# A change to a kernel

A Trainium2 kernel in Tile. Each change is traced through the code before it is run; then its result is given, and at the end why.

## The inputs

From the reference program:

~~~python
D_MODEL = 1024
BATCH = 1
SEQ = 256
DEPTH = 2
GRID_W = 64
CTX_LEN = 256
HEAD_DIM = 64
NA_HEADS = 8
NA_WIN_R = 8
NA_WIN_C = 16
NA_QBLK_C = 16
NA_KBAND_C = 32
FN_GROUPS = 8
FN_GROUP_DIM = 64
WA_HEADS = 8
WA_KV_HEADS = 2
WA_WINDOW = 128
WA_BLOCK = 128
D_FF = 2816
N_BRANCH = 3
N_MOD = 9
ROPE_BASE = 10000.0
EPS = 1e-6
NEG_INF = -1e30
NA_W = NA_HEADS * HEAD_DIM
FN_W = FN_GROUPS * FN_GROUP_DIM
WA_QW = WA_HEADS * HEAD_DIM
WA_KVW = WA_KV_HEADS * HEAD_DIM
BRANCH_W = NA_W
O_NA_K = NA_W
O_NA_V = 2 * NA_W
O_FN = 3 * NA_W
O_WA_Q = O_FN + FN_W
O_WA_K = O_WA_Q + WA_QW
O_WA_V = O_WA_K + WA_KVW
O_GATE = O_WA_V + WA_KVW
P_IN = O_GATE + N_BRANCH * D_MODEL
kernel_name = "hybrid_natten_fnet_swa_prefix_dit"
_drawn_inputs = setup_inputs
def setup_inputs(seed: int = 0) -> dict:
    key = jax.random.key(seed)
    ks = jax.random.split(key, 19)
    D = D_MODEL
    def nrm(k, shape, scale):
        return jax.random.normal(k, shape, jnp.float32) * scale
    return {
        "x": nrm(ks[0], (BATCH, SEQ, D), 1.0),
        "c": nrm(ks[1], (BATCH, D), 1.0),
        "ctx": nrm(ks[2], (BATCH, CTX_LEN, D), 1.0),
        "c_ctx": nrm(ks[3], (D,), 1.0),
        "w_ada": nrm(ks[4], (DEPTH, D, N_MOD * D), D ** -0.5),
        "b_ada": nrm(ks[5], (DEPTH, N_MOD * D), 0.02),
        "g_ffn1": 1.0 + nrm(ks[6], (DEPTH, D), 0.02),
        "ffn1_w13": nrm(ks[7], (DEPTH, D, 2 * D_FF), D ** -0.5),
        "ffn1_w2": nrm(ks[8], (DEPTH, D_FF, D), D_FF ** -0.5),
        "g_mix": 1.0 + nrm(ks[9], (DEPTH, D), 0.02),
        "w_in": nrm(ks[10], (DEPTH, D, P_IN), D ** -0.5),
        "na_bias": nrm(ks[11], (DEPTH, NA_HEADS, 2 * NA_WIN_R - 1, 2 * NA_WIN_C - 1), 0.1),
        "wa_sink": nrm(ks[12], (DEPTH, WA_HEADS), 1.0),
        "w_br": nrm(ks[13], (DEPTH, N_BRANCH, BRANCH_W, D), BRANCH_W ** -0.5),
        "w_out": nrm(ks[14], (DEPTH, D, D), D ** -0.5),
        "g_ffn2": 1.0 + nrm(ks[15], (DEPTH, D), 0.02),
        "ffn2_w13": nrm(ks[16], (DEPTH, D, 2 * D_FF), D ** -0.5),
        "ffn2_w2": nrm(ks[17], (DEPTH, D_FF, D), D_FF ** -0.5),
        "g_final": 1.0 + nrm(ks[18], (D,), 0.02),
    }
def setup_inputs(seed=0):
    import zlib
    import numpy as np
    out = dict(_drawn_inputs(seed))
    spreads = {}
    factors = {'g_ffn1': 4.955,
     'g_mix': 5.431,
     'na_bias': 8.0,
     'wa_sink': 8.0,
     'g_ffn2': 5.591,
     'g_final': 2.904}
    for name, (base, spread) in spreads.items():
        noise = np.random.default_rng([zlib.crc32(name.encode()), seed]).standard_normal(out[name].shape)
        drawn = base * np.exp(spread * noise) if base else spread * noise
        out[name] = jnp.asarray(drawn.astype(out[name].dtype))
    for name, factor in factors.items():
        out[name] = (out[name] * factor).astype(out[name].dtype)
    return out
~~~

## The kernel

This version passes the check below.

~~~python
from contextlib import ExitStack
import numpy as np
import concourse.bass as bass
from concourse import mybir
F32 = mybir.dt.float32
F32R = mybir.dt.float32r
AF = mybir.ActivationFunctionType
ALU = mybir.AluOpType
PSUM = bass.MemoryType.PSUM
D = 1024
KD = D // 128
DEPTH = 2
NLAT = 256
NCTX = 256
NT = NLAT + NCTX
DFF = 2816
KH = DFF // 2 // 128
HD = 64
GRID_W = 64
ROWS = NLAT // GRID_W
WIN_R = 8
WIN_C = 16
WINDOW = 128
O_NA_Q, O_NA_K, O_NA_V, O_FN, O_WA_Q, O_WA_K, O_WA_V, O_GATE = (
    0, 512, 1024, 1536, 2048, 2560, 2688, 2816)
EPS = 1e-6
NEG = -1e30
SUB = 8
N_SUB = 424
N_ACT = 60
TAIL = 3
FOLD = (1, 2, 3)
EARLY_GATES = 6, 12
DUES = [[0.76, 0.237, 2.231, 2.747, 2.824, 1.036, 0.573, 0.572, 1, 7.458],
        [0.8, 0.9, 1.044, 1.349, 1.9, 0.994, 0.21, 0.494, 2, 5.963]]
class Weights:
    def __init__(self, nc, src, raw_p, w_p):
        self.nc, self.src, self.raw_p, self.w_p = nc, src, raw_p, w_p
        self.order, self.pos = [], 0
        self.loaded = self.n_hi = self.n_lo = 0
        self.raw, self.hi, self.lo = {}, {}, {}
        self.on_tile = None
        self.lo_engine = nc.vector
        self.ahead = 1
    def load_to(self, n):
        while self.loaded < min(n, N_SUB):
            t = self.raw_p.tile([128, SUB * 128], F32, tag="raw", name="raw")
            self.nc.sync.dma_start(out=t, in_=self.src[self.loaded])
            self.raw[self.loaded] = t
            self.loaded += 1
    def hi_to(self, n):
        while self.n_hi < min(n, N_SUB):
            i = self.n_hi
            self.load_to(i + 1)
            wh = self.w_p.tile([128, SUB * 128], F32R, tag="w", name="wh")
            self.nc.scalar.activation(out=wh, in_=self.raw[i], func=AF.Copy)
            self.hi[i] = wh
            self.n_hi += 1
    def lo_to(self, n):
        while self.n_lo < min(n, N_SUB):
            i = self.n_lo
            self.hi_to(i + 1)
            wl = self.w_p.tile([128, SUB * 128], F32R, tag="w", name="wl")
            self.lo_engine.tensor_tensor(out=wl, in0=self.raw.pop(i), in1=self.hi[i].bitcast(F32), op=ALU.subtract)
            self.lo[i] = wl
            self.n_lo += 1
    def align(self, n):
        while self.pos % n:
            self.next(None)
    def next(self, key, width=1):
        n, o = divmod(self.pos, SUB)
        assert o + width <= SUB
        if o == 0:
            self.hi.pop(n - 1, None)
            self.lo.pop(n - 1, None)
            self.lo_to(n + 1)
            self.hi_to(n + 1 + self.ahead)
            self.load_to(self.n_lo + 5)
        elif o == SUB // 2:
            self.lo_to(n + 1 + self.ahead)
        if self.on_tile and o % self.tile_step == 2:
            self.on_tile()
        self.order.append((key, width))
        self.pos += width
        s = slice(o * 128, (o + width) * 128)
        return self.hi[n][:, s], self.lo[n][:, s]
class Background:
    def __init__(self, em):
        self.em = em
        self.steps, self.at = [], 0
        self.done = {(0, 0), (0, 1)}
        self.loads, self.tiles, self.n_loaded = [], {}, 0
        for l in range(DEPTH):
            for g in range(9):
                if (l, g) in self.done:
                    continue
                nv = 2 if (l == 0 or g < 5) else 1
                for j in range(KD):
                    self.loads.append((l, g, j))
                    for v in range(nv):
                        self.steps.append((self._sum, (l, g, j, v, len(self.loads) - 1)))
                self.steps.append((self._fin, (l, g, nv)))
    def load_to(self, n):
        em = self.em
        while self.n_loaded < min(n, len(self.loads)):
            t = em.raw_p.tile([128, D], F32, tag="ada", name="ada", bufs=2)
            em.nc.sync.dma_start(out=t, in_=em.d["w_ada"][self.loads[self.n_loaded]])
            self.tiles[self.n_loaded] = t
            self.n_loaded += 1
    def _sum(self, l, g, j, v, i):
        self.load_to(i + 1)
        self.em.ada_sum(self.tiles[i], l, g, j, v)
        if self.steps[self.at][0] != self._sum or self.steps[self.at][1][4] != i:
            self.tiles.pop(i)
            self.load_to(i + 3)
        return True
    def _fin(self, l, g, nv):
        self.em.ada_finish(l, g, slice(0, nv), slice(0, KD))
        self.done.add((l, g))
    def step(self, n):
        while n > 0 and self.at < len(self.steps):
            f, a = self.steps[self.at]
            self.at += 1
            if f(*a):
                n -= 1
    def need(self, l, g):
        while (l, g) not in self.done:
            self.step(1)
class Norm:
    def __init__(self, em, l, g, n, ready=None):
        self.em, self.l, self.g, self.n, self.ready = em, l, g, n, ready
        self.r, self.sums, self.u, self.hn = {}, {}, {}, {}
        self.work, self.at, self.late = {}, 0, lambda: None
        vs = range(n // 256)
        self.order = [(v, k) for v in vs for k in range(KD)]
    def stage1(self, *vs):
        em, nc = self.em, self.em.nc
        ps = em.ps()
        n = 2 * len(vs)
        for i in range(n):
            s = slice(vs[0] * 256 + i * 128, vs[0] * 256 + (i + 1) * 128)
            nc.tensor.matmul(ps[:, i:i + 1], lhsT=em.ssq[:, s], rhs=em.mean, start=True, stop=em.sq7 is None)
            if em.sq7 is not None:
                nc.tensor.matmul(ps[:, i:i + 1], lhsT=em.sq7[:, s], rhs=em.mean, start=False, stop=True)
        t, r = em.small(), em.small()
        nc.vector.tensor_scalar(out=t[:, :n], in0=ps[:, :n], scalar1=EPS, scalar2=None, op0=ALU.add)
        nc.vector.reciprocal(out=r[:, :n], in_=t[:, :n])
        s = em.small()
        nc.scalar.activation(out=s[:, :n], in_=r[:, :n], func=AF.Sqrt)
        for i, v in enumerate(vs):
            self.sums[v] = s[:, 2 * i:2 * i + 2]
    def stage2(self, *vs):
        em = self.em
        ps = em.ps()
        for i, v in enumerate(vs):
            for j in range(2):
                c = slice(i * 256 + j * 128, i * 256 + (j + 1) * 128)
                em.nc.tensor.matmul(ps[:, c], lhsT=self.sums[v][:, j:j + 1].to_broadcast([128, 128]),
                                    rhs=em.ident, start=True, stop=True)
            self.r[v] = ps[:, i * 256:(i + 1) * 256]
    def _step(self, t):
        em, nc = self.em, self.em.nc
        sh, sc = em.mod[self.l, 3 * self.g], em.mod[self.l, 3 * self.g + 1]
        if t < len(self.order):
            v, k = self.order[t]
            s = slice(v * 256, (v + 1) * 256)
            if v == 0:
                self.u[k] = (em.act(), em.act())
            hs = em.tmp()[:, :256]
            nc.vector.scalar_tensor_tensor(out=hs, in0=self.r[v], scalar=sc[:, v, k:k + 1], in1=em.h[k][:, s],
                                           op0=ALU.mult, op1=ALU.mult)
            nc.scalar.activation(out=self.u[k][0][:, s], in_=hs, func=AF.Identity, bias=sh[:, v, k:k + 1])
            self.work[t] = hs
        if 0 <= t - 1 < len(self.order):
            v, k = self.order[t - 1]
            s = slice(v * 256, (v + 1) * 256)
            hi, lo = self.u[k]
            nc.vector.scalar_tensor_tensor(out=lo[:, s], in0=self.work.pop(t - 1), scalar=sh[:, v, k:k + 1],
                                           in1=hi[:, s].bitcast(F32), op0=ALU.add, op1=ALU.subtract)
    def _first(self, k):
        em, nc = self.em, self.em.nc
        hn, u32 = em.tmp(), em.tmp()
        nc.gpsimd.tensor_tensor(out=hn, in0=em.h[k], in1=self.first_r, op=ALU.mult)
        sh, sc = em.mod[self.l, 3 * self.g], em.mod[self.l, 3 * self.g + 1]
        hi, lo = self.u[k] = em.act(), em.act()
        for out in (hi, u32):
            for v in range(2):
                s = slice(v * 256, (v + 1) * 256)
                nc.scalar.activation(out=out[:, s], in_=hn[:, s], func=AF.Identity,
                                     scale=sc[:, v, k:k + 1], bias=sh[:, v, k:k + 1])
        self.late = lambda: (nc.vector if k % 2 else nc.gpsimd).tensor_tensor(
            out=lo, in0=u32, in1=hi.bitcast(F32), op=ALU.subtract)
    def chunks(self, k):
        if self.ready:
            while self.at < min(k + 2, KD):
                late = self.late
                self._first(self.at)
                late()
                self.at += 1
                if self.at + 1 < KD:
                    self.ready(self.at + 1)
            if self.at == KD:
                self.late()
                self.late = lambda: None
            return
        while self.at < min(k + 2, len(self.order) + 1):
            if self.at < len(self.order):
                v, c = self.order[self.at]
                self.em.bg.need(self.l, 3 * self.g + 1)
                if v not in self.r:
                    self.stage1(v)
                    self.stage2(v)
            self._step(self.at)
            self.at += 1
    def all(self):
        return [self.u[k] for k in range(KD)]
class Emit:
    def __init__(self, ctx, tc, d):
        self.tc, self.nc, self.d = tc, tc.nc, d
        pool = lambda name, bufs, **k: ctx.enter_context(tc.tile_pool(name=name, bufs=bufs, **k))
        self.const = pool("const", 1)
        self.act_p = pool("act", N_ACT)
        self.raw_p = pool("raw", 5)
        self.w_p = pool("w", 8)
        self.mod_p = pool("mod", 2)
        self.sm_p = pool("sm", 4)
        self.ps_p = pool("ps", 8, space=PSUM)
        self.W = Weights(self.nc, d["ws"], self.raw_p, self.w_p)
        self.mod = {}
    def ps(self):
        return self.ps_p.tile([128, 512], F32, tag="ps", name="ps")
    def act(self):
        return self.act_p.tile([128, NT], F32R, tag="act", name="act")
    def tmp(self):
        return self.act_p.tile([128, NT], F32, tag="act", name="tmp")
    def small(self, n=4):
        return self.sm_p.tile([128, n], F32, tag="sm", name="sm", bufs=16)
    def mm3(self, ps, w, x, start, stop):
        mm = self.nc.tensor.matmul
        mm(ps, lhsT=w[0], rhs=x[0], start=start, stop=False)
        mm(ps, lhsT=w[0], rhs=x[1], start=False, stop=False)
        mm(ps, lhsT=w[1], rhs=x[0], start=False, stop=stop)
    def split(self, src, dst, scale=None):
        nc = self.nc
        hi, lo = dst
        if scale is None:
            nc.scalar.activation(out=hi, in_=src, func=AF.Copy)
            nc.vector.tensor_tensor(out=lo, in0=src, in1=hi.bitcast(F32), op=ALU.subtract)
        else:
            nc.scalar.activation(out=hi, in_=src, func=AF.Copy, scale=scale)
            nc.vector.scalar_tensor_tensor(out=lo, in0=src, scalar=scale, in1=hi.bitcast(F32),
                                           op0=ALU.mult, op1=ALU.subtract)
    def ada_sum(self, w, l, g, j, v, half=None):
        if (l, g) not in self.mod:
            self.mod[l, g] = self.mod_p.tile([128, 2, KD], F32, tag=f"mod{g}", name=f"mod{g}")
        m = self.mod[l, g][:, v, j:j + 1]
        ks = slice(0, D) if half is None else slice(half * 512, half * 512 + 512)
        self.nc.vector.tensor_tensor_reduce(out=self.dump[:, ks], in0=w, in1=self.silu_row[:, v, ks], scale=1.0,
                                            scalar=m if half else 0.0, op0=ALU.mult, op1=ALU.add, accum_out=m)
    def ada_finish(self, l, g, vs, js, src=None):
        nc = self.nc
        m = self.mod[l, g][:, vs, js]
        b = self.b_ada[:, l, g, js][:, None, :].to_broadcast(list(m.shape))
        nc.vector.tensor_tensor(out=m, in0=m if src is None else src, in1=b, op=ALU.add)
        if g in (1, 4, 7):
            gain = self.gains[:, l, g // 3, js][:, None, :].to_broadcast(list(m.shape))
            nc.vector.scalar_tensor_tensor(out=m, in0=m, scalar=1.0, in1=gain, op0=ALU.add, op1=ALU.mult)
        elif g in (2, 8):
            nc.vector.tensor_scalar(out=m, in0=m, scalar1=0.5, scalar2=None, op0=ALU.mult)
    def first_loads(self, half):
        self.first_w["scale", half] = [self.tmp() for _ in range(KD)]
        for i, t in enumerate(self.first_w["scale", half]):
            self.nc.sync.dma_start(out=t, in_=self.d["w_ada_sc"][half, i])
        yield
        for k in range(half * 4, half * 4 + 4):
            self.first_w[k] = [self.tmp() for _ in range(2)]
            for i, t in enumerate(self.first_w[k]):
                self.nc.sync.dma_start(out=t, in_=self.d["w_ada"][0, 0, k, :, i * 512:i * 512 + 512])
            if k % 2:
                self.W.load_to(min(3, k // 2 + 1))
    def first_scale(self, half):
        nc = self.nc
        ps, row, pt = self.ps(), self.tmp(), self.ps()
        for i, w in enumerate(self.first_w.pop(("scale", half))):
            nc.tensor.matmul(ps[:2, :], lhsT=self.silu_c[:, i, :], rhs=w, start=i == 0, stop=i == KD - 1)
            if i % 2:
                yield
        nc.scalar.activation(out=row[:2, :], in_=ps[:2, :], func=AF.Copy)
        for j in range(4):
            nc.tensor.matmul(pt[:, 2 * j:2 * j + 2], lhsT=row[:2, j * 128:j * 128 + 128], rhs=self.ident[:2, :2],
                             start=True, stop=True)
        if half == 0:
            self.mod[0, 1] = self.mod_p.tile([128, 2, KD], F32, tag="mod1", name="mod1")
        self.ada_finish(0, 1, slice(0, 2), slice(half * 4, half * 4 + 4),
                        pt[:, :8].rearrange("p (j v) -> p v j", v=2))
    def first_shift(self, k):
        for half, w in enumerate(self.first_w.pop(k)):
            for v in range(2):
                self.ada_sum(w, 0, 0, k, v, half)
        self.ada_finish(0, 0, slice(0, 2), slice(k, k + 1))
    def setup(self):
        nc, d = self.nc, self.d
        c = self.const
        cin = c.tile([128, KD, 2], F32, name="cin")
        nc.sync.dma_start(out=cin, in_=d["c"])
        self.silu_c = c.tile([128, KD, 2], F32, name="silu_c")
        nc.scalar.activation(out=self.silu_c, in_=cin, func=AF.Silu)
        self.ident = c.tile([128, 128], F32, name="ident")
        nc.sync.dma_start(out=self.ident, in_=d["ident"])
        rows = [self.tmp() for _ in range(4)]
        for i, t in enumerate(rows):
            nc.sync.dma_start(out=t[:1, :], in_=d["c_row"][i:i + 1])
        self.b_ada = c.tile([128, DEPTH, 9, KD], F32, name="b_ada")
        nc.sync.dma_start(out=self.b_ada, in_=d["b_ada"])
        self.gains = c.tile([128, DEPTH, 3, KD], F32, name="gains")
        nc.sync.dma_start(out=self.gains, in_=d["gains"])
        self.first_w = {}
        loads = self.first_loads(0), self.first_loads(1)
        next(loads[0])
        self.h = [c.tile([128, NT], F32, name=f"h{k}") for k in range(KD)]
        for k in range(KD):
            nc.sync.dma_start(out=self.h[k], in_=d["h"][k])
        for _ in loads[0]:
            pass
        for _ in loads[1]:
            pass
        self.silu_row = c.tile([128, 2, D], F32, name="silu_row")
        self.dump = c.tile([128, D], mybir.dt.bfloat16, name="dump")
        self.bg = Background(self)
        self.mean = c.tile([128, 1], F32, name="mean")
        nc.vector.memset(self.mean, 1.0 / D)
        ones = c.tile([1, 128], F32, name="ones")
        nc.vector.memset(ones, 1.0)
        self.W.lo_engine = nc.gpsimd
        for i, t in enumerate(rows):
            ps = self.ps()
            nc.tensor.matmul(ps, lhsT=ones, rhs=t[:1, :], start=True, stop=True)
            nc.scalar.activation(out=self.silu_row[:, i // 2, i % 2 * 512:i % 2 * 512 + 512], in_=ps, func=AF.Silu)
        scale = self.first_scale(0)
        for _ in range(KD // 2):
            next(scale)
        for k in range(KD):
            self.stat(k, 0, NT, True)
        norm = Norm(self, 0, 0, NT, self.first_shift)
        next(scale, None)
        norm.stage1(0, 1)
        self.first_shift(0)
        self.W.hi_to(1)
        self.W.lo_to(1)
        norm.stage2(0, 1)
        norm.first_r = self.tmp()
        nc.scalar.activation(out=norm.first_r[:, :256], in_=norm.r[0], func=AF.Copy)
        nc.scalar.activation(out=norm.first_r[:, 256:], in_=norm.r[1], func=AF.Copy)
        self.first_shift(1)
        self.g_fin = c.tile([128, KD], F32, name="g_fin")
        self.cos = c.tile([128, NLAT], F32, name="cos")
        self.sin = c.tile([128, NLAT], F32, name="sin")
        self.masks = c.tile([128, 11, NLAT], F32, name="masks")
        nc.gpsimd.memset(self.masks[:, 10, :], 0.0)
        self.sink = c.tile([128, DEPTH, 4, 4], F32, name="sink")
        self.nsink = c.tile([128, DEPTH, 4, 4], F32, name="nsink")
        return norm
    def setup_mix(self):
        nc, d = self.nc, self.d
        nc.sync.dma_start(out=self.g_fin, in_=d["g_final"])
        nc.sync.dma_start(out=self.cos, in_=d["cos"])
        nc.sync.dma_start(out=self.sin, in_=d["sin"])
        nc.sync.dma_start(out=self.masks[:, 8:10, :], in_=d["wa_mask"])
        nc.sync.dma_start(out=self.sink, in_=d["sink"].partition_broadcast(128))
        yield
        nc.gpsimd.tensor_scalar(out=self.nsink, in0=self.sink, scalar1=-1.0, scalar2=None, op0=ALU.mult)
    def mix_loads(self, l):
        self.raw_dft = [self.tmp() for _ in range(2)]
        self.nc.sync.dma_start(out=self.raw_dft[0], in_=self.d["dft_n"])
        self.nc.sync.dma_start(out=self.raw_dft[1][:, :256], in_=self.d["dft_d"])
        self.na_bias_load(l, 0)
        self.na_bias_load(l, 1)
    def stat(self, j, lo, hi, first=False):
        nc = self.nc
        h = self.h[j][:, lo:hi]
        if j == 0:
            self.ssq, self.sq7 = self.tmp(), None
            nc.gpsimd.tensor_tensor(out=self.ssq[:, lo:hi], in0=h, in1=h, op=ALU.mult)
        elif j < KD - 1 or first:
            sq = self.tmp()[:, :hi - lo]
            if first:
                nc.scalar.activation(out=sq, in_=h, func=AF.Square)
            else:
                nc.gpsimd.tensor_tensor(out=sq, in0=h, in1=h, op=ALU.mult)
            add = nc.vector if first else nc.gpsimd
            add.tensor_tensor(out=self.ssq[:, lo:hi], in0=self.ssq[:, lo:hi], in1=sq, op=ALU.add)
        else:
            if self.sq7 is None:
                self.sq7 = self.tmp()
            nc.scalar.activation(out=self.sq7[:, lo:hi], in_=h, func=AF.Square)
    def add_to_h(self, ps, l, g, j, v):
        h = self.h[j][:, v * 256:(v + 1) * 256]
        self.nc.vector.scalar_tensor_tensor(out=h, in0=ps, scalar=self.mod[l, g][:, v, j:j + 1], in1=h,
                                            op0=ALU.mult, op1=ALU.add)
    def project_out(self, tiles, x, l, gate, n, nxt):
        kx = len(x)
        def group(j, lo, hi):
            ps = self.ps()
            for k in range(kx):
                w = self.W.next(tiles(j, k))
                self.mm3(ps[:, :hi - lo], w, (x[k][0][:, lo:hi], x[k][1][:, lo:hi]), k == 0, k == kx - 1)
            for v in range(lo // 256, hi // 256):
                self.add_to_h(ps[:, v * 256 - lo:(v + 1) * 256 - lo], l, gate, j, v)
            if nxt is not None:
                self.stat(j, lo, hi)
        tail = TAIL if nxt is not None and n == NT else 0
        for j in range(KD - tail):
            group(j, 0, n)
        for j in range(KD - tail, KD):
            group(j, 0, NLAT)
        if nxt is None:
            return
        if not tail:
            nxt.stage1(0)
            nxt.stage2(0)
        for i in range(tail):
            group(KD - tail + i, NLAT, NT)
            if i == 0:
                nxt.stage1(0)
            elif i == 1:
                nxt.stage2(0)
                nxt.chunks(3)
    def ffn(self, l, which, n, norm, nxt):
        nc, W = self.nc, self.W
        gate = 2 if which == 1 else 8
        w13, w2 = f"ffn{which}_w13", f"ffn{which}_w2"
        def swish(pa, pb):
            s = self.tmp()
            nc.scalar.activation(out=s[:, :n], in_=pa[:, :n], func=AF.Silu)
            nc.vector.tensor_tensor(out=s[:, :n], in0=s[:, :n], in1=pb[:, :n], op=ALU.mult)
            gh, gl = self.act(), self.act()
            self.split(s[:, :n], (gh[:, :n], gl[:, :n]))
            return gh, gl
        def first(passes):
            pss = [self.ps() for _ in range(4)]
            W.lo_engine = nc.gpsimd if norm.ready else nc.vector
            for vs in passes:
                lo, hi = 256 * vs[0], 256 * (vs[-1] + 1)
                for k in range(KD):
                    norm.chunks(vs[0] * KD + k + (not norm.ready))
                    if norm.ready:
                        if k == 0:
                            scale = self.first_scale(1)
                        for _ in range(2):
                            next(scale, None)
                    if vs == (0,) and n == NT:
                        if k == 2:
                            norm.stage1(1)
                        elif k == 4:
                            norm.stage2(1)
                    x = tuple(t[:, lo:hi] for t in norm.u[k])
                    for q in range(4):
                        w = W.next((w13, l, k * 128, (q % 2) * DFF + (q // 2) * 128))
                        self.mm3(pss[q][:, lo:hi], w, x, k == 0, k == KD - 1)
            W.lo_engine = nc.vector
            W.ahead = 2
            return [swish(pss[0], pss[1]), swish(pss[2], pss[3])]
        for half in range(2):
            g = []
            if half == 0:
                g = first([(0, 1)] if norm.ready else [(0,), (1,)] if n == NT else [(0,)])
                u = norm.all()
                ux = [(a[:, :n], b[:, :n]) for a, b in u]
            self.W.on_tile = lambda: self.bg.step(1)
            self.W.tile_step = 4 if l == 0 else 8
            for i in range(half * KH + len(g), (half + 1) * KH):
                pss = self.ps(), self.ps()
                for ab in range(2):
                    for k in range(KD):
                        w = W.next((w13, l, k * 128, ab * DFF + i * 128))
                        self.mm3(pss[ab][:, :n], w, ux[k], k == 0, k == KD - 1)
                g.append(swish(*pss))
            if half == 0:
                self.bg.need(l, gate)
            if half and which == 1:
                if l == 0:
                    self.mix_setup = self.setup_mix()
                    next(self.mix_setup)
                self.mix_loads(l)
            if half:
                self.W.on_tile = None
            self.project_out(lambda j, k: (w2, l, (half * KH + k) * 128, j * 128), g, l, gate, n,
                             nxt if half else None)
    def project_rows(self, l, u, col, lo, hi, before=None):
        pss = [self.ps() for _ in range(lo, hi, 128)]
        self.W.align(4)
        mm = self.nc.tensor.matmul
        for k in range(KD):
            if before:
                before(k)
            w = self.W.next(("w_in", l, k * 128, col), 4)
            for t, ps in enumerate(pss):
                s = slice(lo + t * 128, lo + (t + 1) * 128)
                mm(ps, lhsT=u[k][0][:, s], rhs=w[0], start=k == 0, stop=False)
                mm(ps, lhsT=u[k][0][:, s], rhs=w[1], start=False, stop=False)
                mm(ps, lhsT=u[k][1][:, s], rhs=w[0], start=False, stop=k == KD - 1)
        return pss
    def split_heads(self, ps):
        out = []
        for a in range(2):
            t = self.act()
            t4 = t.rearrange("p (h s d) -> p h s d", s=2, d=HD)
            src = ps[:, a * 256:(a + 1) * 256].rearrange("p (h d) -> p h d", d=HD)
            self.split(src, (t4[:, :, 0, :], t4[:, :, 1, :]))
            out.append(t)
        return out
    def fourier(self, l, norm, n):
        nc, d = self.nc, self.d
        raw = self.raw_dft
        def lat(k):
            norm.chunks(k)
            if k == 2:
                norm.stage1(1)
            elif k == 4:
                norm.stage2(1)
        def pairs(pss):
            out = []
            for ps in pss:
                t = (self.act(), self.act())
                self.split(ps, t)
                out.append(t)
            return out
        def folded(pss):
            t, a, b = self.tmp(), self.tmp(), self.tmp()
            nc.scalar.activation(out=t, in_=pss[1], func=AF.Copy)
            nc.vector.tensor_tensor(out=a, in0=pss[0], in1=t, op=ALU.add)
            nc.vector.tensor_tensor(out=b, in0=pss[0], in1=t, op=ALU.subtract)
            return a, b
        x = self.project_rows(l, norm.u, O_FN, 0, NLAT, lat)
        norm.chunks(KD + 1)
        parts, x = x, []
        def ctx(k):
            norm.chunks(KD + k)
            if k == 5:
                x.append(folded(parts))
        if n > NLAT:
            parts = self.project_rows(l, norm.u, O_FN, NLAT, n, ctx)
        else:
            norm.chunks(2 * KD)
        yield
        x.append(folded(parts))
        self.W.lo_engine = nc.vector
        yield
        x = [pairs(t) for t in x]
        yield
        dft, = pairs(raw[:1])
        bd = (self.act(), self.act())
        self.split(raw[1][:, :256], (bd[0][:, :256], bd[1][:, :256]))
        yield
        ys, out = [], []
        def along_tokens(fc):
            fs = slice(fc * 128, (fc + 1) * 128)
            pss = []
            for s in range(n // 256):
                ps = self.ps()
                for i, t in enumerate(x[s]):
                    c = slice(i * 256, (i + 1) * 256)
                    self.mm3(ps[:, c], (t[0][:, fs], t[1][:, fs]), (dft[0][:, c], dft[1][:, c]), True, True)
                pss.append(ps)
            ys.append([])
            for ps in pss:
                t = (self.act(), self.act())
                v = "p (c e k) -> p e c k"
                self.split(ps.rearrange("p (e c k) -> p e c k", e=2, c=2),
                           [a.rearrange(v, e=2, c=2) for a in t])
                ys[-1].append(t)
        def along_channels(fc):
            ps = self.ps()
            for s, y in enumerate(ys[fc]):
                for i in range(2):
                    b, c = slice(i * 128, (i + 1) * 128), slice(i * 256, (i + 1) * 256)
                    self.mm3(ps[:, s * 256:(s + 1) * 256], (bd[0][:, b], bd[1][:, b]),
                             (y[0][:, c], y[1][:, c]), i == 0, i == 1)
            ys[fc] = None
            f = self.act()[:, :n], self.act()[:, :n]
            self.split(ps[:, :n].rearrange("p (s e k) -> p s e k", e=2, k=128),
                       [a.rearrange("p (s k e) -> p s e k", e=2, k=128) for a in f])
            out.append(f)
        for fc in range(4):
            along_tokens(fc)
            if fc >= 2:
                along_channels(fc - 2)
        along_channels(2)
        along_channels(3)
        yield out
    def na_bias_load(self, l, p):
        self.nc.sync.dma_start(out=self.masks[:, p % 2 * 4:p % 2 * 4 + 4, :], in_=self.d["na_bias"][l, p])
    def attention(self, makers, fill):
        nc = self.nc
        blocks = []
        def scores(b, i):
            nk, k0 = len(b["kc"]) * 128, b["kc"][0] * 128
            hp, qt = divmod(i, 2)
            qs = slice(b["q0"] + qt * 128, b["q0"] + qt * 128 + 128)
            ps = self.ps()
            q, k, k_lo = b["q"][hp], b["k"][hp], b["k"][2 + hp]
            nc.tensor.matmul(ps[:, :nk], lhsT=q[:, qs], rhs=k[:, k0:k0 + nk], start=True, stop=False)
            nc.tensor.matmul(ps[:, :nk], lhsT=q[:, qs], rhs=k_lo[:, k0:k0 + nk], start=False, stop=True)
            return ps[:, :nk]
        def weights(b, i, ps):
            nk = len(b["kc"]) * 128
            e, nm = self.tmp(), b["nm"][:, i:i + 1]
            m = b["mask"][i]
            two = lambda t: t.rearrange("p (a k) -> p a k", k=NLAT)
            blocks = (self.masks[:, m:m + 1, :] if nk == NLAT else self.masks[:, m:11:10 - m, :])
            nc.vector.tensor_tensor_reduce(out=two(e[:, :nk]), in0=two(ps), in1=blocks, scale=-1.0,
                                           scalar=b["init"][i], op0=ALU.add, op1=ALU.min, accum_out=nm)
            nc.scalar.activation(out=e[:, :nk], in_=e[:, :nk], func=AF.Exp, scale=-1.0, bias=nm,
                                 accum_out=b["sum"][:, i:i + 1])
            if b["sink"] is not None:
                nc.scalar.activation(out=b["es"][:, i:i + 1], in_=b["sink"][:, i:i + 1], func=AF.Exp, bias=nm)
            b["p"].append(e)
        def normalise(b, i0, i1):
            nk = len(b["kc"]) * 128
            r, s = b["r"][:, i0:i1], b["sum"][:, i0:i1]
            if b["sink"] is not None:
                nc.vector.tensor_tensor(out=s, in0=s, in1=b["es"][:, i0:i1], op=ALU.add)
                yield
            nc.vector.reciprocal(out=r, in_=s)
            yield
            for i in range(i0, i1):
                e = b["p"][i][:, :nk]
                nc.vector.tensor_scalar(out=e, in0=e, scalar1=b["r"][:, i:i + 1], scalar2=None, op0=ALU.mult)
        def transposes(b, c):
            ps = self.ps()
            for i in range(4):
                nc.tensor.transpose(ps[:, i * 128:(i + 1) * 128], b["p"][i][:, c * 128:(c + 1) * 128], self.ident)
            t = (self.act(), self.act())
            nc.scalar.activation(out=t[0], in_=ps, func=AF.Copy)
            b["pt"][c] = (t, ps)
        def small_part(b, c):
            t, ps = b["pt"][c]
            nc.vector.tensor_tensor(out=t[1], in0=ps, in1=t[0].bitcast(F32), op=ALU.subtract)
        def values(b, c):
            n = len(b["kc"])
            if c == 0:
                b["ps"] = self.ps(), self.ps()
            t, _ = b["pt"].pop(c)
            for hp in range(2):
                cs = slice(hp * 256, hp * 256 + 256)
                v = b["v"](b["kc"][c], hp)
                for j in range(2):
                    nc.tensor.matmul(b["ps"][hp][:, :256], lhsT=v, rhs=t[j][:, cs],
                                     start=c == 0 and j == 0, stop=c == n - 1 and j == 1)
            if c == n - 1:
                b["t"] = self.tmp()
                for hp in range(2):
                    for j in range(2):
                        nc.scalar.activation(out=b["t"][hp * 64:hp * 64 + 64, j * 256:j * 256 + 256],
                                             in_=b["ps"][hp][j * 64:j * 64 + 64, :256], func=AF.Copy)
        def gather(b):
            add = nc.vector if b is blocks[-1] else nc.gpsimd
            t = b.pop("t")
            add.tensor_tensor(out=b["o"][:, b["q0"]:b["q0"] + 256], in0=t[:, :256], in1=t[:, 256:], op=ALU.add)
            b["left"]()
        def at(g, first, n):
            i, c = divmod(g - first, 4)
            if 0 <= i < len(makers):
                if n is None:
                    n = len(blocks[i]["kc"])
                if c < n:
                    return blocks[i], c
            return None
        for g in range(4 * len(makers) + 8):
            if g % 4 == 0 and g // 4 < len(makers):
                b = makers[g // 4]()
                for name in ("nm", "sum", "es", "r"):
                    b[name] = self.small()
                b["p"], b["pt"] = [], {}
                blocks.append(b)
            x = at(g, 0, 4)
            ps = scores(*x) if x else None
            norms = []
            for i in range(2):
                y = at(g, 3 + 2 * i, 1)
                if y:
                    norms.append(normalise(y[0], 2 * i, 2 * i + 2))
            def more():
                for y in norms:
                    next(y, None)
            more()
            y = at(g, 7, None)
            if y:
                small_part(*y)
            more()
            y = at(g, 6, None)
            if y:
                transposes(*y)
            for i in range(max(0, g // 4 - 4), len(blocks)):
                b = blocks[i]
                if g == 4 * i + 8 + len(b["kc"]) - 1 and "t" in b:
                    gather(b)
            more()
            if x:
                weights(*x, ps)
                if g % 4 == 3 and x[0]["after"]:
                    x[0]["after"]()
            y = at(g, 7, None)
            if y:
                values(*y)
            fill((g + 1) / 4)
        for b in blocks:
            if "t" in b:
                gather(b)
    def mix(self, l, norm, nxt):
        nc, W = self.nc, self.W
        ctxq = l < DEPTH - 1
        n = NT if ctxq else NLAT
        per = n // 256
        fourier = self.fourier(l, norm, n)
        next(fourier)
        u = norm.all()
        if l == 0:
            next(self.mix_setup, None)
        v_na = [self.split_heads(ps) for ps in self.project_rows(
            l, u, O_NA_V, 0, NT, lambda k: next(fourier) if k in FOLD else None)]
        res, pending, later, items, spare, clock = {}, [], [], [], [], [0]
        def project(name, cols, n, evac):
            ps = self.ps()
            for k in range(KD):
                w = W.next(("w_in", l, k * 128, cols))
                self.mm3(ps[:, :n], w, (u[k][0][:, :n], u[k][1][:, :n]), k == 0, k == KD - 1)
                if k == KD - 1:
                    pending.append([evac(name, ps, n), 0])
                yield
        def stack(name, hi, lo, n):
            a, b = self.act(), self.act()
            x, y = slice(0, 64), slice(64, 128)
            if "q" in name[0]:
                moves = (a, x, hi, x), (a, y, lo, x), (b, x, lo, y), (b, y, hi, y)
                res[name] = a, b
            else:
                c, d = self.act(), self.act()
                moves = ((a, x, hi, x), (a, y, hi, x), (b, x, hi, y), (b, y, hi, y),
                         (c, x, lo, x), (c, y, lo, x), (d, x, lo, y), (d, y, lo, y))
                res[name] = a, b, c, d
            for t, i, s, j in moves:
                nc.sync.dma_start(out=t[i, :n].bitcast(F32), in_=s[j, :n].bitcast(F32))
        def plain(scale):
            def evac(name, ps, n):
                hi, lo = self.act(), self.act()
                nc.scalar.activation(out=hi[:, :n], in_=ps[:, :n], func=AF.Copy, scale=scale)
                yield
                nc.vector.scalar_tensor_tensor(out=lo[:, :n], in0=ps[:, :n], scalar=scale,
                                               in1=hi[:, :n].bitcast(F32), op0=ALU.mult, op1=ALU.subtract)
                stack(name, hi, lo, n)
            return evac
        def rope(scale):
            def evac(name, ps, n):
                t, r = self.tmp()[:, :n], self.tmp()[:, :NLAT]
                nc.scalar.activation(out=t, in_=ps[:, :n], func=AF.Copy)
                for b in range(4):
                    o = 32 * (b ^ 1)
                    nc.sync.dma_start(out=r[32 * b:32 * b + 32], in_=t[o:o + 32, :NLAT])
                yield 2
                for x, y, z, op in ((t, t, self.cos, ALU.mult), (r, r, self.sin, ALU.mult), (t, t, r, ALU.add)):
                    nc.gpsimd.tensor_tensor(out=x[:, :NLAT], in0=y[:, :NLAT], in1=z, op=op)
                yield 1
                hi, lo = self.act(), self.act()
                nc.scalar.activation(out=hi[:, :n], in_=t, func=AF.Copy, scale=scale)
                yield
                nc.vector.scalar_tensor_tensor(out=lo[:, :n], in0=t, scalar=scale, in1=hi[:, :n].bitcast(F32),
                                               op0=ALU.mult, op1=ALU.subtract)
                stack(name, hi, lo, n)
            return evac
        def raw(name, ps, n):
            if not spare:
                t = self.tmp()
                spare.extend(t[:, i:i + n] for i in range(0, NT, n))
            t = spare.pop()
            nc.scalar.activation(out=t, in_=ps[:, :n], func=AF.Copy)
            res[name] = t
            yield
        def turn(name, ps, n):
            t = self.tmp()
            nc.scalar.activation(out=t, in_=ps, func=AF.Copy)
            yield
            pt = self.ps()
            for i in range(4):
                nc.tensor.transpose(pt[:, i * 128:(i + 1) * 128], t[:, i * 128:(i + 1) * 128], self.ident)
            yield
            res[name] = self.split_heads(pt)
        def push(due, name, cols, n, evac):
            items.append((due, project(name, cols, n, evac)))
        P = DUES[l]
        for p in range(4):
            due = max(0.0, P[0] * p - P[1])
            push(due, ("nk", p), O_NA_K + 128 * p, NT, plain(1.0))
            push(due, ("nq", p), O_NA_Q + 128 * p, n, plain(0.125))
        push(P[2], "wv", O_WA_V, NT, turn)
        push(P[3], ("wk", 0), O_WA_K, NT, rope(1.0))
        for p in range(4):
            push(P[4] + P[5] * p, ("wq", p), (O_WA_Q + p * 64, O_WA_Q + (p + 4) * 64), n, rope(0.125))
            if p:
                push(P[4] + P[5] * p + P[6], ("gate", p - 1), O_GATE + (p - 1) * D, n, raw)
        n_early = EARLY_GATES[l]
        for i in range(3, n_early):
            push(P[9] + P[7] * (i - 3), ("gate", i), O_GATE + i % 3 * D + i // 3 * 128, n, raw)
        total, points = 0, [(0.0, 0)]
        for due, _ in items:
            total += KD
            if points[-1][0] == due:
                points[-1] = (due, total)
            else:
                points.append((due, total))
        done = [0]
        def pieces(n, force=False):
            for _ in range(n):
                for job in pending + later:
                    if job[1] <= clock[0] or force:
                        break
                else:
                    return
                wait = next(job[0], "end")
                if wait == "end":
                    (pending if job in pending else later).remove(job)
                else:
                    job[1] = clock[0] + (wait or 0)
        def fill(t, n=P[8]):
            k, t = total, t / per
            for (t0, s0), (t1, s1) in zip(points, points[1:]):
                if t <= t1:
                    k = round(s0 + (s1 - s0) * (t - t0) / (t1 - t0))
                    break
            if t <= 0:
                k = points[0][1]
            clock[0] += 1
            pieces(n)
            while done[0] < k:
                if next(items[0][1], 0) == 0:
                    items.pop(0)
                else:
                    done[0] += 1
        def ready(name):
            while name not in res:
                pieces(1, True)
            return res[name]
        o_na, o_wa = [], []
        def split_out(o, p):
            hi, lo = self.act()[:, :n], self.act()[:, :n]
            nc.scalar.activation(out=hi, in_=o[p][:, :n], func=AF.Copy)
            yield
            nc.vector.tensor_tensor(out=lo, in0=o[p][:, :n], in1=hi.bitcast(F32), op=ALU.subtract)
            o[p] = hi, lo
        def left(o, p, lat):
            if o is o_na and (not lat or not ctxq):
                return lambda: later.append([split_out(o, p), 0])
            return lambda: None
        def na_block(p, lat):
            def make():
                if lat:
                    o_na.append(self.tmp())
                return dict(q=ready(("nq", p)), k=ready(("nk", p)), q0=0 if lat else NLAT, o=o_na[p], sink=None,
                            kc=[0, 1, 2, 3] if lat else [2, 3], init=[3e38] * 4, left=left(o_na, p, lat),
                            after=(lambda: self.na_bias_load(l, p + 2)) if lat and p < 2 else None,
                            mask=[p % 2 * 4 + i if lat else 10 for i in range(4)],
                            v=lambda kc, hp: v_na[kc][p // 2][:, (p % 2 * 2 + hp) * 128:(p % 2 * 2 + hp + 1) * 128])
            return make
        def wa_block(p, lat):
            def make():
                if lat:
                    o_wa.append(self.tmp())
                v = ready("wv")
                return dict(q=ready(("wq", p)), k=ready(("wk", 0)), q0=0 if lat else NLAT, o=o_wa[p],
                            sink=self.sink[:, l, p, :], left=left(o_wa, p, lat), kc=[0, 1, 2, 3] if lat else [2, 3], after=None,
                            init=[self.nsink[:, l, p, i:i + 1] for i in range(4)],
                            mask=[8 + i % 2 if lat else 10 for i in range(4)],
                            v=lambda kc, hp: v[kc // 2][:, (kc % 2 * 2 + hp) * 128:(kc % 2 * 2 + hp + 1) * 128])
            return make
        makers = [mk(p, lat) for mk in (na_block, wa_block) for p in range(4) for lat in ([True, False] if ctxq else [True])]
        fill(0.0)
        pieces(4)
        f = next(fourier)
        W.lo_engine = nc.gpsimd
        self.attention(makers, fill)
        W.lo_engine = nc.vector
        while pending or later:
            pieces(1, True)
        early = [ready(("gate", i)) for i in range(n_early)]
        self.merge(l, u, (o_na, f, o_wa), early, n, nxt)
    def merge(self, l, u, branches, early, n, nxt):
        nc, W = self.nc, self.W
        s32, s = [], []
        def split_s(x):
            t = (self.act(), self.act())
            self.split(x[:, :n], (t[0][:, :n], t[1][:, :n]))
            return t[0][:, :n], t[1][:, :n]
        def gates(j):
            sg = []
            for b in range(3):
                if early:
                    t = x = early.pop(0)
                else:
                    t, x = self.tmp(), self.ps()
                    for k in range(KD):
                        w = W.next(("w_in", l, k * 128, O_GATE + b * D + j * 128))
                        self.mm3(x[:, :n], w, (u[k][0][:, :n], u[k][1][:, :n]), k == 0, k == KD - 1)
                nc.scalar.activation(out=t[:, :n], in_=x[:, :n], func=AF.Sigmoid)
                sg.append(t)
            return sg
        parts = branches[0], branches[1], [split_s(x) for x in branches[2]]
        sgs = gates(0)
        for j in range(KD):
            sg = sgs
            if j < KD - 1:
                sgs = gates(j + 1)
            if j == KD - 1:
                s = [split_s(x) for x in s32]
            for b in range(3):
                ps = self.ps()
                for k in range(4):
                    rows = (k * 64, (k + 4) * 64) if b == 2 else k * 128
                    w = W.next((("w_br", b), l, rows, j * 128))
                    self.mm3(ps[:, :n], w, parts[b][k], k == 0, k == 3)
                nc.vector.tensor_tensor(out=sg[b][:, :n], in0=sg[b][:, :n], in1=ps[:, :n], op=ALU.mult)
            t = self.tmp()
            add = nc.gpsimd.tensor_tensor if j < KD - 1 else nc.vector.tensor_tensor
            add(out=t[:, :n], in0=sg[0][:, :n], in1=sg[1][:, :n], op=ALU.add)
            add(out=t[:, :n], in0=t[:, :n], in1=sg[2][:, :n], op=ALU.add)
            s32.append(t)
        s.append(split_s(s32[-1]))
        self.bg.need(l, 5)
        self.project_out(lambda j, k: ("w_out", l, k * 128, j * 128), s, l, 5, n, nxt)
    def finish(self, norm, out):
        nc = self.nc
        for k in range(KD):
            t = self.tmp()
            nc.vector.scalar_tensor_tensor(out=t[:, :NLAT], in0=self.h[k][:, :NLAT], scalar=self.g_fin[:, k:k + 1],
                                           in1=norm.r[0], op0=ALU.mult, op1=ALU.mult)
            nc.sync.dma_start(out=out[k], in_=t[:, :NLAT])
def emit(tc, d, out):
    with ExitStack() as ctx:
        e = Emit(ctx, tc, d)
        ctx.enter_context(tc.manual_schedule())
        norm = e.setup()
        for l in range(DEPTH):
            n = NT if l < DEPTH - 1 else NLAT
            mixed, last, nxt = Norm(e, l, 1, NT), Norm(e, l, 2, n), Norm(e, l + 1, 0, n)
            e.ffn(l, 1, NT, norm, mixed)
            e.mix(l, mixed, last)
            e.ffn(l, 2, n, last, nxt)
            norm = nxt
        e.finish(norm, out)
        assert -(-e.W.pos // SUB) == N_SUB, e.W.pos / SUB
    return e.W.order
def constants():
    f = np.float32
    t = np.arange(NLAT)
    nf = HD // 4
    inv = (f(10000.0) ** (-np.arange(nf, dtype=f) / f(nf))).astype(f)
    ang = np.concatenate([(t // GRID_W).astype(f)[:, None] * inv, (t % GRID_W).astype(f)[:, None] * inv], -1)
    cos, sin = np.cos(ang).T, np.sin(ang).T
    band = np.where(np.abs(t[:, None] - t[None]) <= WINDOW, 0.0, NEG).astype(f).reshape(2, 128, NLAT)
    ang_n = 2 * np.pi * (np.outer(t, t) % NLAT) / NLAT
    ang_n = ang_n[:NLAT // 2]
    dft_n = np.concatenate([wave(ang_n[:, i::2]) for i in range(2) for wave in (np.cos, np.sin)], -1)
    e = np.arange(HD)
    ang_d = 2 * np.pi * (np.outer(e, e) % HD) / HD
    eye = np.eye(2)
    dft_d = np.concatenate([np.kron(eye, np.cos(ang_d)), -np.kron(eye, np.sin(ang_d))], -1) / 128.0
    return {
        "ident": np.eye(128, dtype=f),
        "cos": np.concatenate([cos] * 4, 0),
        "sin": np.concatenate([-sin, sin] * 2, 0),
        "wa_mask": band.transpose(1, 0, 2),
        "dft_n": dft_n,
        "dft_d": dft_d,
    }
def pack(inputs, order):
    w = {k: np.asarray(v) for k, v in inputs.items()}
    a = {k: np.ascontiguousarray(v, dtype=np.float32) for k, v in constants().items()}
    fm = lambda t: t.reshape(t.shape[:-1] + (t.shape[-1] // 128, 128))
    h = np.concatenate([w["x"][0], w["ctx"][0]], 0)
    a["h"] = h.T.reshape(KD, 128, NT)
    a["c"] = fm(np.stack([w["c"][0], w["c_ctx"]])).transpose(2, 1, 0)
    a["c_row"] = np.stack([w["c"][0], w["c_ctx"]]).reshape(4, 512)
    a["b_ada"] = w["b_ada"].reshape(DEPTH, 9, KD, 128).transpose(3, 0, 1, 2)
    a["gains"] = fm(np.stack([w["g_ffn1"], w["g_mix"], w["g_ffn2"]], 1)).transpose(3, 0, 1, 2)
    a["g_final"] = fm(w["g_final"]).T
    a["w_ada"] = w["w_ada"].reshape(DEPTH, D, 9, KD, 128).transpose(0, 2, 3, 4, 1)
    a["w_ada_sc"] = w["w_ada"][0, :, D:2 * D].reshape(KD, 128, 2, 512).transpose(2, 0, 1, 3)
    c, t = np.arange(GRID_W), np.arange(NLAT)
    start = np.clip(c - WIN_C // 2, 0, GRID_W - WIN_C)
    inside = (c[None] >= start[:, None]) & (c[None] < start[:, None] + WIN_C)
    row, col = t // GRID_W, t % GRID_W
    dr = row[None] - row[:, None] + WIN_R - 1
    dc = np.clip(col[None] - col[:, None], 1 - WIN_C, WIN_C - 1) + WIN_C - 1
    b = np.full((DEPTH, 8, NLAT, NLAT), NEG, np.float32)
    inside = np.tile(inside, (ROWS, ROWS))
    b[:, :, inside] = w["na_bias"][:, :, dr[inside], dc[inside]]
    a["na_bias"] = b.reshape(DEPTH, 4, 2, 2, 128, NLAT).transpose(0, 1, 4, 2, 3, 5).reshape(DEPTH, 4, 128, 4, NLAT)
    s = w["wa_sink"]
    a["sink"] = np.stack([s[:, :4], s[:, :4], s[:, 4:], s[:, 4:]], -1)
    ws = np.zeros((N_SUB, 128, SUB * 128), np.float32)
    pos = 0
    def idx(i, n):
        if isinstance(i, tuple):
            return np.concatenate([np.arange(j, j + 64) for j in i])
        return np.arange(i, i + n)
    for key, width in order:
        if key is None:
            pos += 1
            continue
        name, l, r, c = key
        src = w[name[0]][l, name[1]] if isinstance(name, tuple) else w[name][l]
        n, o = divmod(pos, SUB)
        if not isinstance(r, tuple):
            src = src[r:r + 128]
        else:
            src = src[idx(r, 128)]
        src = src[:, idx(c, 0)] if isinstance(c, tuple) else src[:, c:c + 128 * width]
        ws[n, :, o * 128:(o + width) * 128] = src
        pos += width
    a["ws"] = ws
    return {k: np.ascontiguousarray(v) for k, v in a.items()}
SHAPES = {
    "ws": (N_SUB, 128, SUB * 128), "w_ada": (DEPTH, 9, KD, 128, D), "w_ada_sc": (2, KD, 128, 512), "c_row": (4, 512), "h": (KD, 128, NT),
    "c": (128, KD, 2), "b_ada": (128, DEPTH, 9, KD), "gains": (128, DEPTH, 3, 8), "g_final": (128, 8),
    "na_bias": (DEPTH, 4, 128, 4, NLAT), "sink": (DEPTH, 4, 4), "ident": (128, 128),
    "cos": (128, NLAT), "sin": (128, NLAT), "wa_mask": (128, 2, NLAT),
    "dft_n": (128, 2 * NLAT), "dft_d": (128, 256),
}
def kernel(**inputs):
    import concourse.bacc as bacc
    import concourse.tile as tile
    from concourse.bass_utils import run_bass_kernel_spmd
    nc = bacc.Bacc("TRN2", target_bir_lowering=False, num_devices=1, dynamic_dma_scratch_size=1024)
    d = {k: nc.dram_tensor(f"in_{k}", s, F32, kind="ExternalInput").ap() for k, s in SHAPES.items()}
    out = nc.dram_tensor("out_y", (KD, 128, NLAT), F32, kind="ExternalOutput").ap()
    with tile.TileContext(nc) as tc:
        order = emit(tc, d, out)
    arrays = {f"in_{k}": v for k, v in pack(inputs, order).items()}
    r = run_bass_kernel_spmd(nc, [arrays], core_ids=[0])
    y = r.results[0]["out_y"]
    return np.ascontiguousarray(y.reshape(D, NLAT).T).reshape(1, NLAT, D)
~~~

## The check

Each version is built for the chip and then run in the instruction-level simulator with its race detector on. The run must end, and the outputs must be finite and agree with the reference within bounds. A version can fail by a data race, a semaphore race, a deadlock, NaN or inf, wrong values, a read of memory that it has not written, or a refusal by the build. The simulator fills memory that was never written with NaN and refuses most reads of bytes that still belong to an earlier tile. Tile gives a tile its slot at its first write; tiles of one tag take their slots in the order in which the code first writes them, while other ready work may be reordered; a deadlock over slots is found when the kernel is built.

## Change 1, to the kernel above

~~~diff
--- before.py
+++ after.py
@@ -61,7 +61,11 @@
             i = self.n_lo
             self.hi_to(i + 1)
             wl = self.w_p.tile([128, SUB * 128], F32R, tag="w", name="wl")
-            self.lo_engine.tensor_tensor(out=wl, in0=self.raw.pop(i), in1=self.hi[i].bitcast(F32), op=ALU.subtract)
+            raw, n = self.raw.pop(i), SUB * 128
+            step = n if self.lo_engine is self.nc.vector else n // 4
+            for o in range(0, n, step):
+                s = slice(o, o + step)
+                self.lo_engine.tensor_tensor(out=wl[:, s], in0=raw[:, s], in1=self.hi[i][:, s].bitcast(F32), op=ALU.subtract)
             self.lo[i] = wl
             self.n_lo += 1
     def align(self, n):
@@ -844,7 +848,7 @@
         def split_out(o, p):
             hi, lo = self.act()[:, :n], self.act()[:, :n]
             nc.scalar.activation(out=hi, in_=o[p][:, :n], func=AF.Copy)
-            yield
+            yield 1
             nc.vector.tensor_tensor(out=lo, in0=o[p][:, :n], in1=hi.bitcast(F32), op=ALU.subtract)
             o[p] = hi, lo
         def left(o, p, lat):
~~~

### Trace

1. Hunk one, `Weights.lo_to`: the single subtraction `wl = raw - hi` over 1024 columns becomes one instruction when `lo_engine` is VectorE, and four instructions of 256 columns when it is GpSimd. It touches tags `raw` (5 slots) and `w` (8 slots). Hunk two, `split_out`: `yield` becomes `yield 1`, a delay in the `later` job list; it touches tag `act` (60 slots).

2. Hunk one, shapes. `n = SUB * 128 = 1024`, `step` is 1024 or 256. For GpSimd the offsets are 0, 256, 512, 768, each slice [o, o+256): together 1024 columns, no gap and no overlap. For VectorE there is one trip, slice 0 to 1024, as before.

3. Do the names collide? `n` is the parameter of `lo_to`, and the loop reads `while self.n_lo < min(n, N_SUB)`. The new line `raw, n = self.raw.pop(i), SUB * 128` rebinds `n` to 1024. After the first trip the condition becomes `self.n_lo < min(1024, 424)`, that is `n_lo < 424`. So the loop does not stop at the requested count; nothing restores `n`.

4. First call: `self.W.lo_to(1)` in `setup`, after `hi_to(1)`. Trip i=0: `hi_to(1)` does nothing more, `wl` 0 is written by four GpSimd instructions, `n_lo` becomes 1. The old condition 1 < 1 would end. Now 1 < 424 holds, so trip i=1 runs: `hi_to(2)`, load if needed, `wh` 1, `wl` 1. Trips continue to i=423 inside this single call.

5. What does that do to the slots? Tag `w` has `bufs` 8. Each trip first-writes two `w` tiles: wh 0, wl 0, wh 1, wl 1, wh 2, wl 2, wh 3, wl 3 fill the eight. Trip i=4 writes wh 4, the ninth, which needs the slot of wh 0. A slot is freed once all accessors of the earlier tile have been emitted and finished.

6. Who reads wh 0? The `mm3` matmuls through `W.next`, whose `self.hi[n][:, s]` is returned when `pos` is 0 to 7. At the time of the call in `setup`, `pos` is 0: no `next` has run, so these reads come in code order after all 424 trips. wh 0's later readers in the program are the matmuls of `first`, which come after.

7. Could ScalarE's write of wh 4 simply wait while TensorE proceeds? wh 4 waits for the release of wh 0, which depends on matmuls reading wh 0. Those matmuls need `norm.u[0]`, whose `_first` issues `nc.scalar.activation(out=out[:, s], ...)`. The code enters `tc.manual_schedule()`, and the ACT queue is strict FIFO: the wh 4 to wh 423 activations stand in ScalarE's order before those of `_first`, and before `norm.first_r`. So wh 4 waits for the matmuls, the matmuls wait for ScalarE's later work: a cycle.

8. Would reordering break the cycle? Even where ready work may be reordered, the tiles of one tag are first written in code order. `act` tiles for `u` could then go ahead. But the matmuls of wh 0 could run, and wh 4 then follow, only if the scheduler moves activations ahead of a blocked one; the name `manual_schedule` suggests program order per engine. Its definition is not printed.

9. The loads: tag `raw` has 5 slots; each trip's `load_to(i + 1)` adds one tile, released after the activation and the subtraction of that trip. Raw 8 waits for the subtraction of tile 3, which is done; raw 9 waits for tile 4, which is blocked. The SP queue behind then holds every later DMA too, such as `self.cos` and the `ada` tiles, deepening the cycle.

10. Could stale data be read instead? All writes carry tracked dependencies, so wh 4 is held rather than overwriting live wh 0. `self.hi` keeps every handle until `next` pops it, so later lookups find each tile. No finite wrong result comes first. The pops `self.raw.pop(i)` run once per index, so no KeyError; SBUF space does not grow, as pools are fixed.

11. Hunk two: `wait = next(job[0], "end")` then `job[1] = clock[0] + (wait or 0)`; 1 is a legal delay as in `rope`'s `yield 1`. The drain loop `while pending or later: pieces(1, True)` forces the job through before `merge` reads `o_na`. This closes.

12. Weighing: the delay is harmless; the four slices are legal by shape. The rebinding of `n` makes `lo_to(1)` convert all 424 tiles over eight slots before any matmul reads the first, certain on the first call. The slot wait has no release ahead of it in program order, so the forecast is a deadlock over slots, found at the build.

Verdict before the run: it deadlocks (chance of passing: 3 in 100).

### Result

The version deadlocked.

~~~text
DeadlockException: Deadlock detected!
Tile wh_291 (needed by I-292, InstActivation from kernel.py::56) is waiting for a slot of tag 'w' of pool 'w' (bufs=8); all of that tag's slots are held by wh_259, wh_266, wh_273, wh_282, wl_261, wl_268, wl_275, wl_284.
Tile raw_334 (needed by I-335, InstDMACopy from kernel.py::48) is waiting for a slot of tag 'raw' (without tag= or offset=, a tile's tag is its name) of pool 'raw' (bufs=5); all of that tag's slots are held by raw_289, raw_298, raw_307, raw_316, raw_325.
If the tiles on a line above must be live at the same time, raise bufs= for their tag or give some of them another tag.
  line 1039, in kernel: with tile.TileContext(nc) as tc:
~~~

## Trying a fix

Steps 3 to 7 found this fault: `raw, n = self.raw.pop(i), SUB * 128` rebinds the bound of `while self.n_lo < min(n, N_SUB)`. The message's wh_291, waiting on bufs=8, is the ninth `w` tile; raw_334 waits behind it on bufs=5. A repair must keep the parameter's value, so the width takes another name.

~~~diff
--- before.py
+++ after.py
@@ -62,7 +62,7 @@
             self.hi_to(i + 1)
             wl = self.w_p.tile([128, SUB * 128], F32R, tag="w", name="wl")
-            raw, n = self.raw.pop(i), SUB * 128
-            step = n if self.lo_engine is self.nc.vector else n // 4
-            for o in range(0, n, step):
+            raw, cols = self.raw.pop(i), SUB * 128
+            step = cols if self.lo_engine is self.nc.vector else cols // 4
+            for o in range(0, cols, step):
                 s = slice(o, o + step)
                 self.lo_engine.tensor_tensor(out=wl[:, s], in0=raw[:, s], in1=self.hi[i][:, s].bitcast(F32), op=ALU.subtract)
~~~

With `cols` for the width, `lo_to(1)` ends after one trip and tile requests return to the order of the passing kernel. The four slices cover 1024 columns exactly, and no slot count changes. What remains is `yield 1` in `split_out`: it holds an `act` tile and its source slightly longer and may shift the order of first writes against 60 slots. The forced drain still finishes every job before `merge`, so a pass is likely. Chance of passing: 90 in 100.

The patched version passed the check.

The run confirms that freeing the parameter `n` from the width ends the deadlock; the patched version was not run on a chip. The patch cures the fault and gives up nothing: GpSimd still subtracts in four slices, and `yield 1` stays. Both hunks passed together, so this run proves neither alone. No other printed place needs mending.

## Why change 1 failed

The rule: a tile over the slot count of its tag can be written only once an earlier tile of that tag is released, and a release needs every reader of that tile. When the work that those readers depend on is queued behind the blocked write on an engine whose order is fixed, as under `tc.manual_schedule()`, no order exists. Before the change `lo_to` kept its requested count, so `W.next` drew tiles only a few ahead of the matmuls that use them up.

On a chip. The build stops while the instructions are being ordered, so no program exists and nothing reaches a chip.

The trace in hindsight. Step 3 decided it by finding the rebinding, and steps 4 to 7 carried it to the ninth `w` tile. Step 9 is false in one place: "each trip's `load_to(i + 1)` adds one tile". `first_loads` has already loaded three `raw` tiles, so trips 0 to 2 add none; the printed `wh` numbers agree, rising by 7 and 7 and then by 9. Its choice of raw 9 as the blocked load holds. Step 5 also slips in saying that each trip first-writes two `w` tiles: wh 0 was written by `hi_to(1)` before trip 0, as step 4 says, and the count of nine is unchanged. Step 8 rested on a guess about `manual_schedule`, whose definition is not printed; the result shows that no reordering rescued the build. Step 11 closed the delay in `split_out` by reading; the patched version keeps it and passed, which bears that out beside the mended slices.

To carry over. When a change inside a loop assigns a name, check whether the loop condition or any later line already reads that name. If the condition does, evaluate it again after the first trip, and count the tiles that the extra trips write against the pool's slots.
